# A change to a kernel

A Trainium2 kernel in raw Bass. Each change is traced through the code before it is run; then its result is given, and at the end why.

## The inputs

From the reference program:

~~~python
D_MODEL = 1024
BATCH = 1
SEQ = 256
DEPTH = 2
N_MIXERS = 2
N_LAYERS_A = (DEPTH + 1) // 2
N_LAYERS_B = DEPTH // 2
A_HEADS = 4
A_QK_DIM = D_MODEL // (2 * A_HEADS)
A_V_DIM = D_MODEL // A_HEADS
A_CHUNK = 128
A_HQ = A_HEADS * A_QK_DIM
A_HV = A_HEADS * A_V_DIM
A_IN_COLS = 2 * A_HQ + 2 * A_HV + 2 * A_HEADS
B_HEADS = 8
B_HEAD_DIM = D_MODEL // (2 * B_HEADS)
B_V_DIM = 2 * B_HEAD_DIM
B_ROT_DIM = B_HEAD_DIM // 4
ROPE_THETA = 500000.0
Q_BLOCK = 128
B_IN_COLS = 3 * D_MODEL
N_EXPERTS = 16
N_GROUPS = 4
EXPERTS_PER_GROUP = N_EXPERTS // N_GROUPS
TOP_K = 2
D_EXPERT = 512
MOE_BLOCK = 128
EPS = 1e-6
RW_HEADS = 8
RW_HEAD = 64
RW_DIM = RW_HEADS * RW_HEAD
RW_LORA_W = 64
RW_LORA_A = 64
RW_LORA_G = 128
RW_SPLITS = [RW_DIM, 2 * RW_DIM, 3 * RW_DIM, 3 * RW_DIM + RW_LORA_W,
             3 * RW_DIM + RW_LORA_W + RW_LORA_A]
SG_GROUPS = 4
SG_CHUNK = 128
SG_GROUP_DIM = 128
SG_DIM = SG_GROUPS * SG_GROUP_DIM
AB_IN_DIM = AB_SHIFT_DIM + 2 * SG_DIM
MLA_HEADS = 16
def setup_inputs(seed=0):
    out = dict(first_inputs(seed))
    for name, value in second_inputs(seed + 1).items():
        if name != "x":
            out[name + "_2"] = value
    return out
def setup_inputs(seed=0):
    import zlib
    import numpy as np
    out = dict(_drawn_inputs(seed))
    spreads = {}
    factors = {'a_h_norm': 3.146,
     'b_q_norm': 5.425,
     'b_k_norm': 7.773,
     'b_lam_k1': 2.699,
     'b_lam_k2': 3.351,
     'b_o_norm': 3.678,
     'rw_w2_2': 8.0,
     'rw_a0_2': 2.877,
     'rw_k_k_2': 8.0,
     'rw_k_a_2': 4.887,
     'rw_gn_g_2': 8.0,
     'rw_gn_b_2': 7.707,
     'sg_ln_g_2': 8.0,
     'sg_ln_b_2': 8.0,
     'sg_b_2': 2.749,
     'mla_q_norm_2': 8.0,
     'mla_kv_norm_2': 8.0,
     'moe_b_group_2': 8.0,
     'moe_b_expert_2': 8.0}
    for name, (base, spread) in spreads.items():
        noise = np.random.default_rng([zlib.crc32(name.encode()), seed]).standard_normal(out[name].shape)
        drawn = base * np.exp(spread * noise) if base else spread * noise
        out[name] = jnp.asarray(drawn.astype(out[name].dtype))
    for name, factor in factors.items():
        out[name] = (out[name] * factor).astype(out[name].dtype)
    return out
~~~

## The kernel

This version passes the check below. Parts that the changes do not touch are left out, as marked.

~~~python
from contextlib import ExitStack, contextmanager
import math
import numpy as np
import concourse.bass as bass
from concourse import mybir
F32 = mybir.dt.float32
I32 = mybir.dt.int32
ALU = mybir.AluOpType
ACT = mybir.ActivationFunctionType
AX_X = mybir.AxisListType.X
P = 128
D = 1024
KT = D // P
S = 256
# ... lines 15 to 29 left out
CAP = 64
MAXLEFT = 2 * S // CAP
def shape_constants():
# ... lines 33 to 40 left out
    c["iota"] = np.broadcast_to(np.arange(S)[None, :], (P, S))
# ... lines 42 to 115 left out
def linker(eng, sem):
    count = [0]
    def link(ins):
        count[0] += 1
        ins.then_inc(sem, 1)
        eng.wait_ge(sem, count[0])
    return link
def warm(C, func):
    return C.nc.scalar.activation(C.small[:, WARM_COL:WARM_COL + 1], C.small[:, ONE_COL:ONE_COL + 1], func)
class Chip:
    def __init__(self, nc, t, ctx, cnames):
# ... lines 127 to 132 left out
        self.big = sb("scratch", [P, NBUF * BUF])
        self.B = [self.big[:, i * BUF:(i + 1) * BUF] for i in range(NBUF)]
        self.PS = ctx.enter_context(nc.psum_tensor("PS", [P, 8, BANK], F32))
# ... lines 136 to 139 left out
        self.left = sb("left", [1, 20], I32)
# ... lines 141 to 188 left out
def project(C, tag, tiles, units, evict, on="act", nb=4, loads=(), late={}, late_evict=None,
# ... lines 190 to 196 left out
    with stage(nc, tag, "chain summed evicted late_evicted aside reply landed") as (
            block, chain, summed, evicted, late_evicted, aside, reply, landed):
# ... lines 199 to 245 left out
        if late or vector:
            @block.vector
            def _(dve):
                link = linker(dve, chain)
# ... lines 250 to 259 left out
def cm_tiles(C, u, x, cols=None, m=P, kt=KT, at=0):
# ... lines 261 to 264 left out
def tm_tiles(C, u, x, kt=KT, cols=slice(None)):
# ... lines 266 to 268 left out
def norm(C, tag, src, groups, per, mat, n, eps, sq, out, post=None, affine=None, center=None, floor=None,
# ... lines 270 to 279 left out
    with stage(nc, tag, "chain mean_sum centered squared square_sum logged root scaled landed") as (
            block, chain, mean_sum, centered, squared, square_sum, logged, root, scaled, landed):
# ... lines 282 to 290 left out
        def _(dve):
            link = linker(dve, chain)
# ... lines 293 to 360 left out
def modulated_norm(C, tag, gain, shift, scale, loads=()):
# ... lines 362 to 369 left out
def layer_norm(C, tag, src, g, b, loads=()):
# ... lines 371 to 387 left out
def ada_unit(C, pe, at, u, last_u=11):
# ... lines 389 to 400 left out
        last = C.nc.vector.tensor_scalar(acc, w[:, k, :], c, None, ALU.mult) if k == 0 else \
# ... lines 402 to 405 left out
def ada_finish(C, tag, l, units=0, first=0, n=12):
# ... lines 407 to 409 left out
    with stage(nc, tag, "chain summed taken turned") as (block, chain, summed, taken, turned):
# ... lines 411 to 415 left out
        def _(act):
            act.wait_ge(summed, 1)
            nc.scalar.copy(rows, C.PS[:, ADA_BANK, :]).then_inc(taken, 1)
        @block.tensor
        def _(pe):
# ... lines 421 to 424 left out
            pe.wait_ge(taken, 1)
# ... lines 426 to 429 left out
        def _(dve):
            link = linker(dve, chain)
# ... lines 432 to 434 left out
            link(nc.vector.tensor_reduce(m.rearrange("p (u j) -> p u j", j=4), got, AX_X, ALU.add))
# ... lines 436 to 445 left out
def attention(C, tag, items, scale, causal, maps, scores, values, combine, buf, mask):
# ... lines 447 to 449 left out
    W = maps * 2 * P
    E = [buf[:, i * W:(i + 1) * W].rearrange("p (m k) -> p m k", m=maps) for i in range(3)]
# ... lines 452 to 458 left out
    with stage(nc, tag, "chain scored limit expd probs transposed probs_T pv_done out") as (
            block, chain, scored, limit, expd, probs, transposed, probs_T, pv_done, out):
        @block.tensor
        def _(pe):
            for i in range(n + 3):
# ... lines 464 to 473 left out
                if 2 <= i < n + 2:
# ... lines 475 to 478 left out
                    for b in range(nks[j]):
                        last = nc.tensor.transpose(C.PS[:, 2 + j % 2, b * P:(b + 1) * P],
                                                   E[j % 3][:, 0, b * P:(b + 1) * P], C.ident[:, :])
# ... lines 482 to 495 left out
        def _(dve):
            link = linker(dve, chain)
            for i in range(n + 1):
                if i < n:
# ... lines 500 to 506 left out
                    link(nc.vector.tensor_reduce(mx[i % 3], bank(i, 0, nk * P), AX_X, ALU.max))
                    nc.vector.tensor_scalar(mx[i % 3], mx[i % 3], -scale, None, ALU.mult).then_inc(limit, 1)
                if i >= 1:
                    j = i - 1
                    e, s = E[j % 3], sm[j % 3]
# ... lines 512 to 521 left out
        def _(act):
            warm(C, ACT.Exp)
            for i in range(n + 3):
                if i < n:
# ... lines 526 to 528 left out
                    for m in range(maps):
                        last = nc.scalar.activation(E[i % 3][:, m, 0:nks[i] * P], C.PS[:, 6 * (i % 2) + m, 0:nks[i] * P],
# ... lines 531 to 558 left out
def mlstm(C):
# ... lines 560 to 607 left out
    with stage(nc, "ml_gate", "chain abs_z log1p u_ready u_T") as (block, chain, abs_z, log1p, u_ready, u_T):
        @block.vector
        def _(dve):
            link = linker(dve, chain)
# ... lines 612 to 648 left out
    with stage(nc, "ml_mix", "chain bcast clamped expd scored weighted summed taken") as (
            block, chain, bcast, clamped, expd, scored, weighted, summed, taken):
# ... lines 651 to 654 left out
        def _(pe):
            def start(h):
                if h >= 2:
                    pe.wait_ge(taken, h - 1)
# ... lines 659 to 665 left out
            for h in range(4):
# ... lines 667 to 671 left out
                if h:
                    pe.wait_ge(taken, h)
# ... lines 674 to 682 left out
        def _(dve):
            link = linker(dve, chain)
# ... lines 685 to 691 left out
            for h in range(4):
# ... lines 693 to 709 left out
                dve.sem_inc(taken, 1)
# ... lines 711 to 731 left out
def diff_attention(C):
# ... lines 733 to 751 left out
    c2 = float(np.float32(np.round((2 * math.pi - c1) * 2 ** 21) / 2 ** 21))
    c3 = float(np.float32(2 * math.pi - c1 - c2))
    half = float(np.nextafter(np.float32(math.pi), np.float32(0)))
    def tables(dve, link, evicted, aside, reply):
# ... lines 756 to 764 left out
        for i in range(2):
            a, b = lamr[:, 128 * i:128 * i + 64], lamr[:, 128 * i + 64:128 * i + 128]
            link(nc.vector.tensor_tensor(a, a, b, ALU.mult))
            link(nc.vector.tensor_reduce(lam[:, i:i + 1], a, AX_X, ALU.add))
# ... lines 769 to 789 left out
def norm_rope(C, tag, parts, rot, cos, sin):
# ... lines 791 to 798 left out
    with stage(nc, tag, "chain squared square_sum logged root normed scaled turned roped") as (
            block, chain, squared, square_sum, logged, root, normed, scaled, turned, roped):
# ... lines 801 to 832 left out
        def _(dve):
            link = linker(dve, chain)
# ... lines 835 to 889 left out
                               wkv[:, k, g * 1024:(g + 1) * 1024].rearrange("p (h c) -> p h c", c=P)[:, :, 64:128])
                              for k in range(2)], P, 512))
    kind = [i for i in range(len(tiles)) if i not in late]
    def evict(act, i, ps):
        i = kind.index(i)
        if i < 16:
            return nc.scalar.copy(QS[i // 8][0:96, i % 8, :], ps)
        if i < 32:
            return nc.scalar.copy(KS[(i - 16) // 8][0:64, i % 8, :], ps)
        g, tt = divmod(i - 32, 2)
        return nc.scalar.copy(V[:, tt, g * 512:(g + 1) * 512], ps)
    r = slice(64, 96)
    T = tiles3(C.B[7])
    order = sorted(late)
    def late_evict(link, i, ps):
        j = order.index(i) - 1
        if j < 0:
            link(nc.vector.tensor_tensor(T[r, 0, :], ps[r, :], sin[r, :], ALU.mult))
            link(nc.vector.tensor_tensor(kpe[r, :], kpe[r, :], cos[r, :], ALU.mult))
            link(nc.vector.tensor_tensor(kpe[r, :], kpe[r, :], T[r, 0, :], ALU.add))
            for g in range(2):
                last = nc.vector.tensor_copy(KS[g][r, :, :], kpe[r, :].unsqueeze(1).to_broadcast([32, 8, S]))
            return last
        x = QS[j // 4][r, 2 * (j % 4):2 * (j % 4) + 2, :]
        tmp = T[r, 2 * (j % 4):2 * (j % 4) + 2, :]
        wide = lambda y: y[r, :].unsqueeze(1).to_broadcast([32, 2, S])
        link(nc.vector.tensor_tensor(tmp, ps[r, :].rearrange("p (h t) -> p h t", t=S), wide(sin), ALU.mult))
        link(nc.vector.tensor_tensor(x, x, wide(cos), ALU.mult))
        return nc.vector.tensor_tensor(x, x, tmp, ALU.add)
    project(C, "mla_qkv", tiles, 2, evict, nb=8, late=late, late_evict=late_evict)
    attention(C, "mla_att", [(h, qb) for h in range(16) for qb in range(TT)], 96 ** -0.5, True, 1,
              lambda h, mm, qb, nk: [(QS[h // 8][0:96, h % 8, qb * P:(qb + 1) * P], KS[h // 8][0:96, h % 8, 0:nk * P])],
              lambda h, kb: [(V[:, kb, h * 64:(h + 1) * 64], 64, 0)],
              (lambda h, qb: O[64 * (h % 2):64 * (h % 2) + 64, h // 2:h // 2 + 1, qb * P:(qb + 1) * P], None),
              C.big[:, 7 * BUF:9 * BUF], mask)
    T = tiles3(C.B[0])
    project(C, "mla_out", cm_tiles(C, 0, O) + cm_tiles(C, 1, O), 2, add_alpha(C, T), on="dve")
    return T
def cross_attention_loads(C):
    return [(tiles3(C.B[5]), C.t["mem_T"])]
def cross_attention(C, tag):
    nc = C.nc
    M = tiles3(C.B[5])
    Q, K_ = tiles3(C.B[1]), tiles3(C.B[2])
    V = C.B[3].rearrange("p (t v) -> p t v", t=TT)
    O = tiles3(C.B[4])
    tiles = cm_tiles(C, 0, C.X) + cm_tiles(C, 1, C.X) + cm_tiles(C, 2, M) + cm_tiles(C, 3, M) \
        + tm_tiles(C, 4, M) + tm_tiles(C, 5, M)
    def evict(act, i, ps):
        if i < 8:
            return nc.scalar.copy(Q[:, i, :], ps)
        if i < 16:
            return nc.scalar.copy(K_[:, i - 8, :], ps)
        a, tt = divmod(i - 16, 2)
        return nc.scalar.copy(V[:, tt, a * 512:(a + 1) * 512], ps)
    project(C, tag + "in", tiles, 6, evict)
    attention(C, tag + "att", [(h, qb) for h in range(4) for qb in range(TT)], 256 ** -0.5, False, 1,
              lambda h, mm, qb, nk: [(Q[:, 2 * h + k, qb * P:(qb + 1) * P], K_[:, 2 * h + k, :]) for k in range(2)],
              lambda h, kb: [(V[:, kb, h * 256 + x * P:h * 256 + (x + 1) * P], P, x) for x in range(2)],
              (lambda h, qb: O[:, 2 * h:2 * h + 2, qb * P:(qb + 1) * P], None), C.big[:, 5 * BUF:7 * BUF], None)
    T = tiles3(C.B[0])
    project(C, tag + "out", cm_tiles(C, 0, O) + cm_tiles(C, 1, O), 2, add_alpha(C, T), on="dve")
    return T
class Moe:
    def __init__(self, C, E):
        self.E, self.cap = E, CAP
        self.htok = C.B[6].rearrange("p (t d) -> p t d", t=TT)
        self.yacc = tiles3(C.B[7])
        b = C.big[:, 8 * BUF:10 * BUF]
        self.xg = b[:, 0:1024].rearrange("p (k c) -> p k c", k=KT)
        self.yg = b[:, 1024:2048]
        self.gT = b[:, 2048:2048 + S]
        self.gT_next = b[:, 3840:3840 + S]
        self.pick = b[:, 2304:2560].rearrange("p (t c) -> p t c", t=TT)
        self.sil = b[:, 2560:3072]
        self.actT = b[:, 3072:3584].rearrange("p (f c) -> p f c", f=4)
        self.pick_w = b[:, 3584:3840].rearrange("p (t c) -> p t c", t=TT)
        self.act = C.act_rows[:, :]
        w = E + 2
        self.rank = C.route[:, 0:2 * w].rearrange("p (t e) -> p t e", t=TT)
# ... lines 970 to 975 stand in the diff
def pick_first(nc, link, v, iota1, hot, tmp, mx, shape):
    link(nc.vector.tensor_reduce(mx, v, AX_X, ALU.max))
    link(nc.vector.tensor_tensor(tmp, v, mx.unsqueeze(2).to_broadcast(shape), ALU.is_equal))
    link(nc.vector.scalar_tensor_tensor(tmp, tmp, -1000.0, iota1.unsqueeze(1).to_broadcast(shape), ALU.mult, ALU.add))
    link(nc.vector.tensor_reduce(mx, tmp, AX_X, ALU.min))
    link(nc.vector.tensor_tensor(hot, tmp, mx.unsqueeze(2).to_broadcast(shape), ALU.is_equal))
def route_loads(C, M, w_router, rows, NL):
    b = C.B[4]
    wr = b[:, 0:KT * NL].rearrange("p (k n) -> p k n", k=KT)
    return [(wr[:, :, a:a + w.shape[1]], w.rearrange("(k p) n -> p k n", p=P)) for a, w in w_router] \
        + rows(b[:, 288:288 + NL]) + [(b[:, 384:384 + P], C.const("key_lt")), (M.iota, C.const("iota"))]
def moe1_loads(C):
    return route_loads(C, Moe(C, 16), [(0, C.t["w_router"])], lambda br: [(br, C.row("router_bias"))], 16)
def moe2_loads(C, l):
    t = C.t
    return route_loads(C, Moe(C, 32), [(0, t["moe_w_group_2"][l]), (4, t["moe_w_expert_2"][l])],
                       lambda br: [(br[:, 0:4], C.row("moe_b_group_2", 4 * l, 4)),
                                   (br[:, 4:36], C.row("moe_b_expert_2", 32 * l, 32))], 36)
def route(C, tag, M, X, hier):
    nc = C.nc
    E, G = M.E, 4
    per = E // G
    NL = E + G if hier else E
    b = C.B[4]
    wr = b[:, 0:KT * NL].rearrange("p (k n) -> p k n", k=KT)
    br = b[:, 288:288 + NL]
    lt = b[:, 384:384 + P]
    o = [512]
    def take(n, w=None):
        at = o[0]
        o[0] += TT * n
        return b[:, at:at + TT * n].rearrange("p (t n) -> p t n", t=TT)
    lg, sc = take(NL), take(NL)
    tmp, h1, h2, mk, sel, gs = take(E), take(E), take(E), take(E), take(E), take(E)
    pair = take(24)
    gtmp, ghot = take(G), take(G)
    mx, s1, s2, s3 = (take(1).rearrange("p t n -> p (t n)") for _ in range(4))
    cnt = take(E)
    iota1 = C.small[:, 32:32 + E]
    ghot_in = b[:, 1900:1912]
    sh, gsh = [P, TT, E], [P, TT, G]
    with stage(nc, tag, "chain logits sig chosen ranks ex") as (block, chain, logits, sig, chosen, ranks, ex):
        @block.tensor
        def _(pe):
            for tt in range(TT):
                for k in range(KT):
                    last = nc.tensor.matmul(C.PS[:, tt, 0:NL], X[:, k, tt * P:(tt + 1) * P], wr[:, k, :],
                                            start=(k == 0), stop=(k == KT - 1))
            last.then_inc(logits, 1)
            for tt in range(TT):
                for k in range(KT):
                    last = nc.tensor.transpose(C.PS[:, 4 + 2 * tt + k // 4, (k % 4) * P:(k % 4 + 1) * P],
                                               X[:, k, tt * P:(tt + 1) * P], C.ident[:, :])
            last.then_inc(logits, 1)
            pe.wait_ge(chosen, 1)
            nc.tensor.matmul(C.PS[:, 2, 0:E], lt, sel[:, 0, :], start=True, stop=True)
            nc.tensor.matmul(C.PS[:, 2, 64:64 + E], lt, sel[:, 1, :], start=True, stop=False)
            nc.tensor.matmul(C.PS[:, 2, 64:64 + E], C.ones[:, :], sel[:, 0, :], start=False, stop=True)
            for tt in range(TT):
                last = nc.tensor.matmul(C.PS[:, 3, 0:E], C.ones[:, :], sel[:, tt, :], start=(tt == 0), stop=(tt == 1))
            last.then_inc(ranks, 1)
        @block.scalar
        def _(act):
            act.wait_ge(logits, 1)
            lps = C.PS[:, 0:2, 0:NL]
            if hier:
                nc.scalar.copy(lg, lps).then_inc(sig, 1)
            else:
                nc.scalar.activation(lg, lps, ACT.Sigmoid).then_inc(sig, 1)
            act.wait_ge(logits, 2)
            for tt in range(TT):
                nc.scalar.copy(M.htok[:, tt, :], C.PS[:, 4 + 2 * tt:6 + 2 * tt, :].rearrange("p b n -> p (b n)"))
            if hier:
                act.wait_ge(ex, 1)
                nc.scalar.activation(ghot_in[:, 0:10], ghot_in[:, 0:10], ACT.Exp).then_inc(sig, 1)
        @block.vector
        def _(dve):
            link = linker(dve, chain)
            dve.wait_ge(sig, 1)
            link(nc.vector.tensor_scalar(iota1, M.iota[:, 0:E], 1001.0, None, ALU.add))
            link(nc.vector.tensor_tensor(sc, lg, br.unsqueeze(1).to_broadcast([P, TT, NL]), ALU.add))
            if hier:
                gsc, esc = sc[:, :, 0:G], sc[:, :, G:NL]
            else:
                esc = sc
                gsc = gtmp
                v = sc.rearrange("p t (g e) -> p (t g) e", e=per)
                pv = pair.rearrange("p t n -> p (t n)")[:, 0:48].rearrange("p (g n) -> p g n", n=6)
                TG = TT * G
                link(nc.vector.tensor_tensor(pv[:, :, 0:3], v[:, :, 1:4], v[:, :, 0:1].to_broadcast([P, TG, 3]), ALU.add))
                link(nc.vector.tensor_tensor(pv[:, :, 3:5], v[:, :, 2:4], v[:, :, 1:2].to_broadcast([P, TG, 2]), ALU.add))
                link(nc.vector.tensor_tensor(pv[:, :, 5:6], v[:, :, 3:4], v[:, :, 2:3], ALU.add))
                link(nc.vector.tensor_reduce(gsc.rearrange("p t g -> p (t g)"), pv, AX_X, ALU.max))
            gt = gs[:, :, 0:G]
            if hier:
                link(nc.vector.tensor_reduce(s3, gsc, AX_X, ALU.max))
                gin = ghot_in[:, 0:8].rearrange("p (t g) -> p t g", t=TT)
                link(nc.vector.tensor_tensor(gin, gsc, s3.unsqueeze(2).to_broadcast(gsh), ALU.subtract))
            pick_first(nc, link, gsc, iota1[:, 0:G], ghot, gt, mx, gsh)
            link(nc.vector.tensor_scalar(gt, ghot, 1.0, -NEG, ALU.subtract, ALU.mult))
            for tt in range(TT):
                g3 = lambda x: x[:, tt, :].rearrange("p (g e) -> p g e", e=per)
                link(nc.vector.tensor_tensor(g3(mk), g3(esc), ghot[:, tt, :].unsqueeze(2).to_broadcast([P, G, per]), ALU.mult))
                link(nc.vector.tensor_tensor(g3(mk), g3(mk), gt[:, tt, :].unsqueeze(2).to_broadcast([P, G, per]), ALU.add))
            if hier:
                link(nc.vector.tensor_reduce(s1, mk, AX_X, ALU.max))
            pick_first(nc, link, mk, iota1, h1, tmp, mx, sh)
            link(nc.vector.scalar_tensor_tensor(mk, h1, 2 * NEG, mk, ALU.mult, ALU.add))
            if hier:
                link(nc.vector.tensor_reduce(s2, mk, AX_X, ALU.max))
                link(nc.vector.tensor_tensor(ghot_in[:, 8:10], s2, s1, ALU.subtract))
                dve.sem_inc(ex, 1)
            pick_first(nc, link, mk, iota1, h2, tmp, mx, sh)
            link(nc.vector.tensor_tensor(sel, h1, h2, ALU.add))
            dve.sem_inc(chosen, 1)
            link(nc.vector.memset(M.gate[:, :, E:E + 2], 0.0))
            link(nc.vector.memset(M.rank[:, :, E:E + 2], -1.0))
            gate = M.gate[:, :, 0:E]
            if hier:
                dve.wait_ge(sig, 2)
                e2 = ghot_in[:, 8:10]
                link(nc.vector.tensor_reduce(s1, ghot_in[:, 0:8].rearrange("p (t g) -> p t g", t=TT), AX_X, ALU.add))
                link(nc.vector.tensor_scalar(s2, e2, 1.0, None, ALU.add))
                link(nc.vector.tensor_tensor(s1, s1, s2, ALU.mult))
                link(nc.vector.reciprocal(s1, s1))
                link(nc.vector.tensor_tensor(s2, s1, e2, ALU.mult))
                link(nc.vector.tensor_tensor(gate, h1, s1.unsqueeze(2).to_broadcast(sh), ALU.mult))
                link(nc.vector.tensor_tensor(tmp, h2, s2.unsqueeze(2).to_broadcast(sh), ALU.mult))
                link(nc.vector.tensor_tensor(gate, gate, tmp, ALU.add))
            else:
                link(nc.vector.tensor_tensor(tmp, lg, sel, ALU.mult))
                link(nc.vector.tensor_reduce(s1, tmp, AX_X, ALU.add))
                link(nc.vector.reciprocal(s1, s1))
                link(nc.vector.tensor_tensor(gate, tmp, s1.unsqueeze(2).to_broadcast(sh), ALU.mult))
            dve.wait_ge(ranks, 1)
            rank = M.rank[:, :, 0:E]
# ... lines 1112 to 1138 stand in the diff
            col = bass.ds(e + x, 1)
            c = slice(64 * x, 64 * x + 64)
            nc.vector.tensor_scalar(M.pick[:, tt, c], M.iota[:, 0:64], M.rank[:, tt, col], None, ALU.is_equal)
            last = nc.vector.tensor_scalar(M.pick_w[:, tt, c], M.iota[:, 0:64], M.rank[:, tt, col], M.gate[:, tt, col],
                                           ALU.is_equal, ALU.mult)
    last.then_inc(done, 1)
def gather(C, M, w, done):
    nc = C.nc
    for k in range(KT):
        for tt in range(TT):
            nc.tensor.matmul(C.PS[:, k // 4, (k % 4) * P:(k % 4) * P + w], M.htok[:, tt, k * P:(k + 1) * P],
                             M.pick[:, tt, 0:w], start=(tt == 0), stop=(tt == 1))
    for tt in range(TT):
        last = nc.tensor.transpose(C.PS[0:w, 3, tt * P:(tt + 1) * P], M.pick_w[:, tt, 0:w], C.ident[:, :])
    last.then_inc(done, 1)
def take_gathered(C, M, w, done):
    nc = C.nc
    for g in range(2):
        nc.scalar.copy(M.xg[:, 4 * g:4 * g + 4, 0:w], C.PS[:, g, :].rearrange("p (k c) -> p k c", c=P)[:, :, 0:w])
    nc.scalar.copy(M.gT_next[0:w, :], C.PS[0:w, 3, 0:S]).then_inc(done, 1)
def row_product(C, x, ws, bank, col=slice(None)):
    nc = C.nc
    n = x.shape[1]
    for k in range(n):
        for i, w in enumerate(ws):
            last = nc.tensor.matmul(C.PS[64 * i:64 * i + 64, bank, :], x[:, k, 64 * i:64 * i + 64], w[:, k, col],
                                    start=(k == 0), stop=(k == n - 1))
    return last
def turn_act(C, M, w, bank):
    nc = C.nc
    for f in range(4):
        last = nc.tensor.transpose(C.PS[:, bank, f * P:f * P + w], M.act[0:w, f * P:(f + 1) * P], C.ident[0:w, 0:w])
    return last
def scatter_quarter(C, M, q, w, bank, gT):
    nc = C.nc
    for j in range(2):
        d = 2 * q + j
        last = nc.tensor.matmul(C.PS[:, bank, j * S:(j + 1) * S], M.yg[0:w, d * P:(d + 1) * P], gT[0:w, :],
                                start=True, stop=True)
    return last
def accumulate(C, M, q, bank, done):
    nc = C.nc
    y = M.yacc[:, 2 * q:2 * q + 2, :].rearrange("p j t -> p (j t)")
    nc.vector.tensor_tensor(y, y, C.PS[:, bank, :], ALU.add).then_inc(done, 1)
def experts(C, tag, M, sources):
    nc = C.nc
# ... lines 1185 to 1193 stand in the diff
                for j in range(6):
                    v = u0 + RING + j
                    src = sources[j // 2](2 * i + (2 + j % 2))
                    sp.wait_ge(C.slot_free[v % RING], i + v // RING)
                    sp.dma_start(C.unit(v), src).then_inc(C.slot_loaded[v % RING], 16)
            C.refill(sp, u0 + 6 * (pairs - 1), 6)
        @block.tensor
        def _(pe):
            def arrived(i, j):
                for u in (u0 + j, u0 + j + 1):
                    pe.wait_ge(C.slot_loaded[u % RING], i * 16 + 16 * (u // RING + 1))
            def scatter(p):
                pe.wait_ge(y_taken, 2 * p + 2)
                pe.wait_ge(added, 4 * p + 1)
                for q in range(4):
                    if q == 3:
                        pe.wait_ge(added, 4 * p + 2)
                    scatter_quarter(C, M, q, P, SB[q], M.gT).then_inc(scattered, 1)
            pe.wait_ge(picked, 1)
            gather(C, M, P, gathered)
            with pe.Fori(0, pairs) as p:
                pe.wait_ge(taken, p + 1)
                arrived(p, 0)
                row_product(C, M.xg, [C.unit(u0), C.unit(u0 + 1)], 2).then_inc(gate_done, 1)
                arrived(p, 2)
                row_product(C, M.xg, [C.unit(u0 + 2), C.unit(u0 + 3)], 3).then_inc(up_done, 1)
                scatter(p)
                pe.wait_ge(act_ready, p + 1)
                turn_act(C, M, P, 4).then_inc(act_turned, 1)
                pe.wait_ge(picked, p + 2)
                gather(C, M, P, gathered)
                pe.wait_ge(actT_ready, p + 1)
                pe.wait_ge(added, 4 * p + 4)
                arrived(p, 4)
                for half in range(2):
                    row_product(C, M.actT, [C.unit(u0 + 4), C.unit(u0 + 5)], 5 + half,
                                slice(half * 512, (half + 1) * 512)).then_inc(down_done, 1)
            scatter(pairs)
        @block.scalar
        def _(act):
            act.wait_ge(gathered, 1)
            take_gathered(C, M, P, taken)
            with act.Fori(0, pairs) as p:
                act.wait_ge(gate_done, p + 1)
                for j in range(2):
                    act.sem_inc(C.freed(u0 + j), 1)
                nc.scalar.activation(M.sil, C.PS[:, 2, :], ACT.Silu).then_inc(silu_done, 1)
                act.wait_ge(act_turned, p + 1)
                nc.scalar.copy(M.actT, C.PS[:, 4, :].rearrange("p (f c) -> p f c", c=P)).then_inc(actT_ready, 1)
                act.wait_ge(gathered, p + 2)
                nc.scalar.copy(M.gT, M.gT_next).then_inc(gT_moved, 1)
                act.wait_ge(gT_moved, p + 1)
                take_gathered(C, M, P, taken)
                for half in range(2):
                    act.wait_ge(down_done, 2 * p + (half + 1))
                    if half:
                        for j in range(4, 6):
                            act.sem_inc(C.freed(u0 + j), 1)
# ... lines 1252 to 1261 stand in the diff
                dve.wait_ge(silu_done, p + 1)
                dve.wait_ge(up_done, p + 1)
                for j in range(2, 4):
                    dve.sem_inc(C.freed(u0 + j), 1)
                nc.vector.tensor_tensor(M.act, M.sil, C.PS[:, 3, :], ALU.mult).then_inc(act_ready, 1)
                for q in range(4):
                    dve.wait_ge(scattered, 4 * p + (q + 1))
                    accumulate(C, M, q, SB[q], added)
            for q in range(4):
                dve.wait_ge(scattered, 4 * pairs + q + 1)
                accumulate(C, M, q, SB[q], added)
    C.used += 6 * pairs
def experts_left(C, tag, M, sources):
    nc = C.nc
    names = "gate_in up_in down_in picked gathered taken gate_done silu_done act_ready act_turned actT_ready down_done y_taken scattered added"
    with stage(nc, tag, names) as (block, gate_in, up_in, down_in, picked, gathered, taken, gate_done, silu_done, act_ready, act_turned,
                                   actT_ready, down_done, y_taken, scattered, added):
        def blocks(eng, body):
            count = eng.value_load(M.left[0:1, 0:1], min_val=0, max_val=MAXLEFT)
            with eng.If(count > 0):
                with eng.Fori(0, count) as n:
                    body(n)
        def entry(eng, at, n, top):
            return eng.value_load(M.left[0:1, bass.ds(n + at, 1)], min_val=0, max_val=top)
        @block.sync
        def _(sp):
            def body(n):
                e = entry(sp, 1, n, M.E - 1)
                srcs = [s(e) for s in sources]
                sp.wait_ge(down_done, n + 1)
                for dst, src, loaded in zip(M.ow, srcs, (gate_in, up_in, down_in)):
                    sp.dma_start(dst, src).then_inc(loaded, 16)
            blocks(sp, body)
        @block.tensor
        def _(pe):
            pe.sem_inc(down_done, 1)
            def body(n):
                pe.wait_ge(added, n + 1)
                pe.wait_ge(picked, n + 1)
                gather(C, M, 64, gathered)
                pe.wait_ge(taken, n + 1)
                pe.wait_ge(gate_in, n * 16 + 16)
                row_product(C, M.xg, [M.ow[0]], 2)
                pe.wait_ge(up_in, n * 16 + 16)
                row_product(C, M.xg, [M.ow[1]], 3).then_inc(gate_done, 1)
                pe.wait_ge(act_ready, n + 1)
                turn_act(C, M, P, 4).then_inc(act_turned, 1)
                pe.wait_ge(actT_ready, n + 1)
                pe.wait_ge(down_in, n * 16 + 16)
                row_product(C, M.actT, [M.ow[2]], 5, slice(0, 512))
                row_product(C, M.actT, [M.ow[2]], 6, slice(512, 1024)).then_inc(down_done, 1)
                pe.wait_ge(y_taken, n + 1)
                for q in range(4):
                    last = scatter_quarter(C, M, q, 64, q, M.gT_next)
                last.then_inc(scattered, 1)
            blocks(pe, body)
        @block.scalar
        def _(act):
            def body(n):
                act.wait_ge(gathered, n + 1)
                take_gathered(C, M, 64, taken)
                act.wait_ge(gate_done, n + 1)
                nc.scalar.activation(M.sil[0:64, :], C.PS[0:64, 2, :], ACT.Silu).then_inc(silu_done, 1)
                act.wait_ge(act_turned, n + 1)
                nc.scalar.copy(M.actT[:, :, 0:64],
                               C.PS[:, 4, :].rearrange("p (f c) -> p f c", c=P)[:, :, 0:64]).then_inc(actT_ready, 1)
                act.wait_ge(down_done, n + 2)
                nc.scalar.copy(M.yg[0:64, :], C.PS[0:64, 5:7, :].rearrange("p b n -> p (b n)")).then_inc(y_taken, 1)
            blocks(act, body)
        @block.vector
        def _(dve):
            dve.sem_inc(added, 1)
            def body(n):
                e, first = entry(dve, 1, n, M.E - 1), entry(dve, 9, n, S - 64)
                for tt in range(TT):
                    col = bass.ds(e, 1)
                    want = M.iota[:, bass.ds(first, 64)]
                    nc.vector.tensor_scalar(M.pick[:, tt, 0:64], want, M.rank[:, tt, col], None, ALU.is_equal)
                    last = nc.vector.tensor_scalar(M.pick_w[:, tt, 0:64], want, M.rank[:, tt, col], M.gate[:, tt, col],
                                                   ALU.is_equal, ALU.mult)
                last.then_inc(picked, 1)
                dve.wait_ge(silu_done, n + 1)
                nc.vector.tensor_tensor(M.act[0:64, :], M.sil[0:64, :], C.PS[0:64, 3, :], ALU.mult).then_inc(act_ready, 1)
                dve.wait_ge(scattered, n + 1)
                y = M.yacc.rearrange("p j t -> p (j t)")
                nc.vector.tensor_tensor(y, y, C.PS[:, 0:4, :].rearrange("p b n -> p (b n)"), ALU.add).then_inc(added, 1)
# ... lines 1348 to 1350 left out
    M = Moe(C, 16)
# ... lines 1352 to 1366 left out
    M = Moe(C, 32)
# ... lines 1368 to 1390 left out
def mixer_ab(C):
    nc, t = C.nc, C.t
    B = C.B
# ... lines 1394 to 1430 left out
    def gate_norm(dve, link, evicted, aside, reply):
        dve.wait_ge(evicted, 6)
        nc.vector.tensor_tensor(ws, ws, le.unsqueeze(1).to_broadcast([P, 4, P]), ALU.mult)
        link(nc.vector.tensor_reduce(mean, z, AX_X, ALU.add))
# ... lines 1435 to 1437 left out
        link(nc.vector.tensor_reduce(var, q3, AX_X, ALU.add))
# ... lines 1439 to 1467 left out
    A, G = half(B[3], 0), half(B[3], 1)
# ... lines 1469 to 1479 left out
    K2, E = half(B[6], 0), half(B[6], 1)
# ... lines 1481 to 1485 left out
    def decays(dve, link, evicted, aside, reply):
        for j in range(4):
            nc.vector.tensor_scalar(KK[:, j, :], k[:, j, :], C.v("rw_k_k_2", j), None, ALU.mult)
        link(nc.vector.memset(E, 1.0))
        link(nc.vector.memset(flat(E).rearrange("p (n c) -> p n c", c=RC)[:, :, 0:1], 0.0))
        dve.wait_ge(evicted, 4)
        link(nc.vector.tensor_scalar(LW, LW, -math.exp(-0.5), None, ALU.mult))
        link(nc.vector.tensor_tensor_scan(flat(CS), flat(E), flat(LW), 0.0, ALU.mult, ALU.add))
# ... lines 1494 to 1499 left out
        for j in range(4):
            nc.vector.scalar_tensor_tensor(E[:, j, :], r[:, j, :], C.v("rw_r_k_2", j), K2[:, j, :], ALU.mult, ALU.mult)
# ... lines 1502 to 1507 left out
    with stage(nc, "rw_scale", "chain expd used bonus") as (block, chain, expd, used, bonus):
        @block.tensor
        def _(pe):
            for j in range(4):
                last = nc.tensor.matmul(C.PS[:, j // 2, (j % 2) * S:(j % 2 + 1) * S], C.ones64[:, :], E[:, j, :],
# ... lines 1513 to 1520 left out
        def _(dve):
            link = linker(dve, chain)
# ... lines 1523 to 1561 left out
    for tb in range(TT):
# ... lines 1563 to 1573 left out
        with stage(nc, f"rw_mat{tb}", "chain product masked turned a_taken") as (block, chain, product, masked, turned, a_taken):
# ... lines 1575 to 1591 left out
            def _(dve):
                link = linker(dve, chain)
# ... lines 1594 to 1615 left out
        with stage(nc, f"rw_inv{tb}", "chain squared grown taken applied solved gturned") as (
                block, chain, squared, grown, taken, applied, solved, gturned):
            @block.tensor
            def _(pe):
                for n in range(3):
                    if n:
                        pe.wait_ge(taken, 2 * n)
# ... lines 1623 to 1627 left out
                    pe.wait_ge(taken, 2 * n + 2)
# ... lines 1629 to 1643 left out
            def _(act):
                for n in range(3):
# ... lines 1646 to 1648 left out
                    nc.scalar.copy(UM, bank8(0)).then_inc(taken, 1)
                    if n < 2:
                        nc.scalar.copy(UT, bank8(2)).then_inc(taken, 1)
                    else:
                        act.sem_inc(taken, 1)
# ... lines 1654 to 1656 left out
            def _(dve):
                link = linker(dve, chain)
# ... lines 1659 to 1682 left out
    with stage(nc, "rw_seq", "chain state read sa update shown intra") as (block, chain, state, read, sa, update, shown, intra):
# ... lines 1684 to 1713 left out
        def _(dve):
            link = linker(dve, chain)
# ... lines 1716 to 1779 left out
        C = Chip(nc, t, ctx, cnames)
        C.plan = weight_plan(t)
# ... lines 1782 to 1868 left out
~~~

## The check

Each version is built for the chip and then run in the instruction-level simulator with its race detector on. The run must end, and the outputs must be finite and agree with the reference within bounds. A version can fail by a data race, a semaphore race, a deadlock, NaN or inf, wrong values, a read of memory that it has not written, or a refusal by the build. The simulator fills memory that was never written with NaN and refuses most reads of bytes that still belong to an earlier tile.

## Change 1, to the kernel above

~~~diff
--- before.py
+++ after.py
@@ -970,6 +970,7 @@
         self.gate = C.route[:, 2 * w:4 * w].rearrange("p (t e) -> p t e", t=TT)
         self.iota = C.route[:, 136:136 + S]
         self.left = C.left
+        self.count = C.B[1][0:1, 544:544 + E]
         self.ow = (C.big[:, 0:4096].rearrange("p (k n) -> p k n", k=KT),
                    C.big[:, 4096:8192].rearrange("p (k n) -> p k n", k=KT),
                    C.big[:, 8192:12288].rearrange("p (k n) -> p k n", k=4))
@@ -1112,27 +1113,30 @@
             link(nc.vector.scalar_tensor_tensor(tmp, C.PS[:, 2, 0:128].rearrange("p (t n) -> p t n", t=TT)[:, :, 0:E], 1.0,
                                                 sel, ALU.add, ALU.mult))
             link(nc.vector.tensor_scalar(rank, tmp, -1.0, None, ALU.add))
-            n = 3 * E
-            o1 = lambda i: C.B[1][0:1, i * 96:i * 96 + n]
-            live, before, key, hit, one = o1(0), o1(1), o1(2), o1(3), o1(4)
-            r3 = lambda x: x.rearrange("p (b e) -> p b e", b=3)
-            for i in range(3):
-                link(nc.vector.tensor_scalar(live[:, i * E:(i + 1) * E], C.PS[0:1, 3, 0:E], float((i + 1) * M.cap), None,
-                                             ALU.is_gt))
-                link(nc.vector.tensor_copy(r3(key)[:, i, :], M.iota[0:1, 0:E]))
-            link(nc.vector.memset(one, 1.0))
-            link(nc.vector.tensor_tensor_scan(before, one, live, 0.0, ALU.mult, ALU.add))
-            link(nc.vector.tensor_copy(M.left[:, 0:1], before[:, n - 1:n]))
-            link(nc.vector.tensor_tensor(before, before, live, ALU.mult))
-            lst = C.B[1][0:1, 512:512 + 16]
-            for j in range(MAXLEFT):
-                link(nc.vector.tensor_scalar(hit, before, float(j + 1), None, ALU.is_equal))
-                link(nc.vector.tensor_tensor(one, hit, key, ALU.mult))
-                link(nc.vector.tensor_reduce(lst[:, j:j + 1], one, AX_X, ALU.add))
-                for i in range(3):
-                    link(nc.vector.tensor_scalar(r3(one)[:, i, :], r3(hit)[:, i, :], float((i + 1) * M.cap), None, ALU.mult))
-                link(nc.vector.tensor_reduce(lst[:, 8 + j:9 + j], one, AX_X, ALU.add))
-            link(nc.vector.tensor_copy(M.left[:, 1:17], lst))
+            nc.vector.tensor_copy(M.count, C.PS[0:1, 3, 0:E])
+def list_left(C, M, link):
+    nc, E = C.nc, M.E
+    n = 3 * E
+    o1 = lambda i: C.B[1][0:1, i * 96:i * 96 + n]
+    live, before, key, hit, one = (o1(i) for i in range(5))
+    r3 = lambda x: x.rearrange("p (b e) -> p b e", b=3)
+    for i in range(3):
+        nc.vector.tensor_scalar(live[:, i * E:(i + 1) * E], M.count, float((i + 1) * M.cap), None, ALU.is_gt)
+        nc.vector.tensor_copy(r3(key)[:, i, :], M.iota[0:1, 0:E])
+    link(nc.vector.memset(one, 1.0))
+    link(nc.vector.tensor_tensor_scan(before, one, live, 0.0, ALU.mult, ALU.add))
+    link(nc.vector.tensor_copy(M.left[:, 0:1], before[:, n - 1:n]))
+    link(nc.vector.tensor_tensor(before, before, live, ALU.mult))
+    lst = C.B[1][0:1, 512:512 + 16]
+    for j in range(MAXLEFT):
+        link(nc.vector.tensor_scalar(hit, before, float(j + 1), None, ALU.is_equal))
+        link(nc.vector.tensor_tensor(one, hit, key, ALU.mult))
+        link(nc.vector.tensor_reduce(lst[:, j:j + 1], one, AX_X, ALU.add))
+        for i in range(3):
+            last = nc.vector.tensor_scalar(r3(one)[:, i, :], r3(hit)[:, i, :], float((i + 1) * M.cap), None, ALU.mult)
+        link(last)
+        link(nc.vector.tensor_reduce(lst[:, 8 + j:9 + j], one, AX_X, ALU.add))
+    link(nc.vector.tensor_copy(M.left[:, 1:17], lst))
 def build_pick(nc, M, e, done):
     for tt in range(TT):
         for x in range(2):
@@ -1185,9 +1189,9 @@
     E, u0 = M.E, C.used
     pairs = E // 2
     SB = (7, 5, 6, 7)
-    names = "picked gathered taken gate_done up_done silu_done act_ready act_turned actT_ready down_done y_taken scattered added gT_moved"
+    names = "picked gathered taken gate_done up_done silu_done act_ready act_turned actT_ready down_done y_taken scattered added gT_moved chain"
     with stage(nc, tag, names) as (block, picked, gathered, taken, gate_done, up_done, silu_done, act_ready, act_turned,
-                                   actT_ready, down_done, y_taken, scattered, added, gT_moved):
+                                   actT_ready, down_done, y_taken, scattered, added, gT_moved, chain):
         @block.sync
         def _(sp):
             with sp.Fori(0, pairs - 1) as i:
@@ -1252,10 +1256,11 @@
                     nc.scalar.copy(M.yg[:, half * 512:(half + 1) * 512], C.PS[:, 5 + half, :]).then_inc(y_taken, 1)
         @block.vector
         def _(dve):
+            build_pick(nc, M, 0, picked)
             nc.vector.memset(M.gT, 0.0).then_inc(y_taken, 1)
             nc.vector.memset(M.yg, 0.0).then_inc(y_taken, 1)
             nc.vector.memset(M.yacc, 0.0).then_inc(added, 1)
-            build_pick(nc, M, 0, picked)
+            list_left(C, M, linker(dve, chain))
             with dve.Fori(0, pairs) as p:
                 dve.wait_ge(gathered, p + 1)
                 build_pick(nc, M, 2 * p + 2, picked)
~~~

### Trace

1. The hunks in order.
 - `Moe.__init__`: new view `self.count = C.B[1][0:1, 544:544 + E]`, one row, in scratch buffer 1.
 - `route`: the list code goes; one unlinked `tensor_copy(M.count, C.PS[0:1, 3, 0:E])` closes the vector block.
 - New function `list_left`: same list, in `C.B[1]` row 0 and `M.left`, with several links dropped.
 - `experts` names: a semaphore `chain` is added at the end of the string and of the tuple.
 - `experts` vector block: `build_pick(nc, M, 0, picked)` moves ahead of the three memsets; `list_left` runs before the loop.

2. Names and addresses. The string has picked, gathered, taken, gate_done, up_done, silu_done, act_ready, act_turned, actT_ready, down_done, y_taken, scattered, added, gT_moved, chain: 15 names, and the tuple unpacks the same 15 in that order. `experts_left` already opens a stage with 15, so the number alone is no novelty. In `B[1]` with E = 32, n = 96: live 0:96, before 96:192, key 192:288, hit 288:384, one 384:480, lst 512:528, count 544:576. With E = 16, n = 48, the five pieces end at 432 and count is 544:560. Nothing overlaps. A buffer holds KT*S = 2048 words, so the row fits.

3. Is the copy of the counts legal, and are the counts ready? VectorE may read fp32 PSUM, and the copy writes fp32 in SBUF on partition 0. Its source is written by the `C.ones` matmuls; `last.then_inc(ranks, 1)` sits on the last of them and `dve.wait_ge(ranks, 1)` precedes the copy. TensorE matmuls complete in program order by the Trainium skill's TensorE page, so bank 3 is whole. All E columns are written, so `M.count` holds no NaN. PE issues nothing more in that stage, so bank 3 has no second user at that time.

4. The copy carries no semaphore, and its reader is in the next stage. Does the end of the stage cover it? The body of `stage` is left out. The printed code has the same need elsewhere: in the non-hier `route`, the scalar block ends with unlinked `nc.scalar.copy(M.htok[:, tt, :], ...)`, and PE reads `M.htok` in `gather` of a later stage. The final `accumulate` in `experts` increments `added`, which nothing in that stage waits for afterwards, yet `experts_left` adds onto `yacc`. The first shows that leaving a stage waits for completion on ScalarE, and likely on VectorE too. The same boundary orders the copy out of bank 3 before the transposes that `gather` writes there.

5. Does anything overwrite `M.count` between the stages? The callers around `M = Moe(C, 16)` and `M = Moe(C, 32)` are left out. Among printed lines, `experts` touches htok (buffer 6), yacc (7), the pieces in buffers 8 and 9, act_rows, route and ring units. `M.ow[0]` is `C.big[:, 0:4096]`, which does include buffer 1, but its DMA is issued only in `experts_left`, a stage after this one since `yacc` is cleared in `experts`. An unseen writer between `route` and `experts` remains a residual that printed lines do not show.

6. First part of `list_left`. For i = 0, 1, 2: write live slice i from `M.count`, write key slice i from iota; six unlinked instructions on disjoint bytes. None reads another. Then `link(memset(one))`: chain 1, wait 1. The scan reads one and live. Is live complete? The PSUM page of the Trainium skill calls the VectorE queue strict FIFO; the VectorE page warns that adjacent read-after-write is unsafe without a semaphore, and that a semaphore or one intervening op removes the stale read. Here the memset is later in the queue than every live write and its completion is waited for. `build_pick` uses the same cover: four writes, one increment, read by PE. Key is covered likewise before `one = hit * key`.

7. The rest with numbers. Scan, chain 2; `M.left[:, 0:1]`, 3; before times live, 4. For j = 0: hit 5, one 6, reduce into lst column 0, 7. Then three `tensor_scalar` overwrite one: the reduce that read it was waited for, and hit was waited for at 5. The three slices are disjoint; `link(last)` attaches 8 to the third, which is the newest instruction, so count and increment agree. Could the reduce into column 8 read stale slices 0 or 1? The wait on the third follows both in FIFO; the reduce is 9. At j = 1, hit is rewritten at 10, after that wait. Middle trip j = 4: links 25 to 29. Last j = 7: 40 to 44; the copy to `M.left[:, 1:17]` is 45. All 16 lst columns are written, since MAXLEFT is 8. The values are the former ones.

8. Does `chain` go wrong with `Fori`? All 45 increments and waits are emitted before `with dve.Fori(0, pairs)`, and only DVE increments or waits on it. Each wait k can be met only by increment k. No semaphore race.

9. The reordering. `build_pick(…, 0)` writes pick and pick_w in buffer 8/9 and reads iota, rank, gate; the memsets write gT at 2048:2304, yg at 1024:2048 and buffer 7. Pick at 2304:2560 and pick_w at 3584:3840 are disjoint from these. PE now may pass `pe.wait_ge(picked, 1)` before the memsets are done. What needs them? `scatter(0)` waits `y_taken >= 2` and `added >= 1`, both supplied only by the memsets: the scalar block first adds to `y_taken` after `down_done >= 1`, which PE gives after `scatter(0)`. The first copy into gT waits `gathered >= 2`, also after it.

10. Could ScalarE's early `take_gathered` collide? It writes xg 0:1024 and gT_next at 3840:4096, neither touched by memsets or by `list_left`. The list reads SBUF only, so PE's and ScalarE's use of banks 0, 1, 2, 3 cannot collide with it. That is why the saved count matters: bank 3 gets transposes at that time.

11. Does the delayed loop deadlock? In trip 0 DVE waits `gathered >= 1`, already produced after `picked` 1. PE proceeds through gate and up products, `scatter(0)` and waits for `act_ready`; DVE reaches it once the list ends, since every link waits on DVE's own work. In middle trip 4 and in the last, `pairs - 1`, picked, gathered and added have the former values: one picked per build, one added from the memset plus four per trip. Only DVE's start is later.

12. `M.left` readers. `value_load` stands only in `experts_left`; the printed part of `experts` does not read it. The list is completed by the wait at 45 and the stage end follows. `M.iota` is the route load that `build_pick` uses, so it is live and whole. All list operands start at partition 0, so no cross-quadrant pair arises.

13. Weighing. No fault is found in addresses, counts, links or stage order. The riskiest new access is the read of `M.count` in the next stage, closed by the stage boundary that `M.htok` already rests on; next is `scan` over unlinked live writes, closed by `link(nc.vector.memset(one, 1.0))`. The unseen callers leave a small doubt about buffer 1. The forecast is a pass.

Verdict before the run: it passes the check (chance of passing: 88 in 100).

### Result

The version passed the check.

## Why change 1 passed

A near version failed with a data race:

~~~text
RaceCondition: Single-core race (core 0)
WRITE(scratch) without proper synchronization with prior op READ(scratch) which is DVE instruction #226, but this WRITE is only synchronized with DVE instructions through #225.
Prior Instruction I-1994 : DVE TensorCopy wait:S[moe1_0e_chain]>=2 out=[dt.int32@left_set:[[20, 1], [1, 1]]] in=[dt.float32@scratch_set+2191:[[20480, 1], [1, 1]]] 
Current Instruction I-1995 : DVE TensorTensor out=[dt.float32@scratch_set+2144:[[20480, 1], [1, 48]]] in=[dt.float32@scratch_set+2144:[[20480, 1], [1, 48]], dt.float32@scratch_set+2048:[[20480, 1], [1, 48]]] op=AluOpType.mult  update:S[moe1_0e_chain]++1
~~~

From that version to this one:

~~~diff
--- before.py
+++ after.py
@@ -1126,5 +1126,5 @@
     link(nc.vector.memset(one, 1.0))
     link(nc.vector.tensor_tensor_scan(before, one, live, 0.0, ALU.mult, ALU.add))
-    nc.vector.tensor_copy(M.left[:, 0:1], before[:, n - 1:n])
+    link(nc.vector.tensor_copy(M.left[:, 0:1], before[:, n - 1:n]))
     link(nc.vector.tensor_tensor(before, before, live, ALU.mult))
     lst = C.B[1][0:1, 512:512 + 16]
~~~

The easiest place to break is `list_left`, where the change drops links among short operations on reused scratch. `before` is read by `tensor_copy(M.left[:, 0:1], before[:, n - 1:n])` and then overwritten by `tensor_tensor(before, before, live, ALU.mult)`. The `link(...)` round the copy makes DVE wait for chain 3 before the overwrite.

The near version lacked only that link. Its message names the pair: the copy reads scratch +2191, and the multiply writes from +2144 over 48 words. With E = 16 that is `before`, 96 words past the row start 2048, and 2191 is its last word. The copy was DVE #226, and the scan's wait covered DVE only "through #225". The rule comes from the message: queue order alone does not order a later write after an earlier read, while a wait on one DVE instruction covers those up to it.

That rule also admits the links that stay dropped. The live and key writes precede `link(nc.vector.memset(one, 1.0))`, and the three slice writes of `one` are disjoint and end in `link(last)`. Whether the missing link would harm a chip is not run; the Trainium skill's VectorE page measures stale reads after writes, not this order.

The trace in hindsight. The forecast was right. Steps 6 and 7 decided it, recounting as 45 links (4, then 8 × 5, then 1). They list the copy into `M.left[:, 0:1]` as link 3 but never ask what it protects: the read of `before` ahead of its overwrite.

Step 11 is false in "PE proceeds through gate and up products, scatter(0) and waits for act_ready". PE stops inside `scatter(0)`, before the fourth quarter, at `added >= 2`. The memset gives 1, and the first `accumulate`, issued after `M.act`, gives 2. There is still no cycle.

Step 6 miscounts `build_pick`: two values of `tt`, two of `x` and two instructions each make eight writes before the one increment, not four. The argument from it stands.

Steps 4 and 5 rested on left-out lines: the `stage` body and the callers between `route` and `experts`. The pass settles both doubts for the simulator.

To carry over. When links are dropped from a chain of small VectorE operations on reused scratch, check for each unlinked instruction not only who reads its output but also who next overwrites its input, and find a wait that covers it before that write.
